# A change to a kernel

A Trainium2 kernel in raw Bass. Each change is traced through the code before it is run; then its result is given, and at the end why.

## The inputs

From the reference program:

~~~python
D_MODEL = 2048
BATCH = 1
SEQ = 256
DEPTH = 2
HEAD_DIM = 128
A_HEADS = 6
A_HALF = HEAD_DIM // 2
A_WIDTH = A_HEADS * HEAD_DIM
B_HEADS = 6
B_WIDTH = B_HEADS * HEAD_DIM
B_Q_RANK = 512
B_KV_RANK = 256
IDX_HEADS = 16
IDX_DIM = 64
TOPK_MAX = 256
C_GROUPS = 4
C_GROUP_DIM = 128
C_WIDTH = C_GROUPS * C_GROUP_DIM
CHUNK = 128
MIX_WIDTH = A_WIDTH + B_WIDTH + C_WIDTH
IN_SIZES = (A_WIDTH, A_WIDTH, A_WIDTH, B_Q_RANK, B_KV_RANK, IDX_DIM, IDX_HEADS, C_WIDTH, C_WIDTH)
IN_COLS = sum(IN_SIZES)
MEM_LEN = 256
X_HEADS = 4
X_DIM = 128
FFN_HIDDEN = ((-(-8 * D_MODEL // 3) + 255) // 256) * 256
REL_BUCKETS = 32
REL_MAX_DIST = 128
REL_HEADS = A_HEADS + B_HEADS
Q_BLOCK = 128
EPS = 1e-6
DEPTH_2 = 1
HEAD_DIM_2 = 64
N_Q_HEADS = D_MODEL // 128
N_KV_HEADS = 4
Q_PER_KV = N_Q_HEADS // N_KV_HEADS
ATTN_W = N_Q_HEADS * HEAD_DIM_2
KV_W = N_KV_HEADS * HEAD_DIM_2
WINDOW = 128
BLOCK = 128
SSM_W = D_MODEL // 2
GROUP = 16
N_GROUPS = SSM_W // GROUP
STATE = 64
NORM_EPS = 1e-6
def setup_inputs(seed=0):
    out = dict(first_inputs(seed))
    for name, value in second_inputs(seed + 1).items():
        if name != "x":
            out[name + "_2"] = value
    return out
def setup_inputs(seed=0):
    import zlib
    import numpy as np
    out = dict(_drawn_inputs(seed))
    spreads = {}
    factors = {'c_ln_g': 2.932,
     'c_ln_b': 6.368,
     'norm_w_2': 8.0,
     'q_norm_w_2': 8.0,
     'k_norm_w_2': 8.0,
     'sinks_2': 8.0,
     'A_re_2': 64.0,
     'A_im_2': 64.0,
     'log_dt_2': 64.0,
     'B_re_2': 64.0,
     'B_im_2': 64.0,
     'C_re_2': 64.0,
     'C_im_2': 64.0,
     'b_glu_2': 53.093}
    for name, (base, spread) in spreads.items():
        noise = np.random.default_rng([zlib.crc32(name.encode()), seed]).standard_normal(out[name].shape)
        drawn = base * np.exp(spread * noise) if base else spread * noise
        out[name] = __import__('jax').numpy.asarray(drawn.astype(out[name].dtype))
    for name, factor in factors.items():
        out[name] = (out[name] * factor).astype(out[name].dtype)
    return out
~~~

## The kernel

This version passes the check below. Parts that the changes do not touch are left out, as marked.

~~~python
import math
from contextlib import ExitStack
import concourse.bass as bass
import numpy as np
from concourse import mybir
F32 = mybir.dt.float32
F32R = mybir.dt.float32r
ALU = mybir.AluOpType
ACT = mybir.ActivationFunctionType
AX = mybir.AxisListType
P = 128
D = 2048
KD = D // P
T = 256
NT = T // P
# ... lines 16 to 24 left out
W = 512
SLOTS = 4
WSLOT = KU * W
PACKED = ("va1",)
class Group:
    def __init__(self, name, kchunks, width, form, unit, index):
# ... lines 31 to 34 left out
        self.units = kchunks // self.ku
        self.parity, self.turn = index % 2, index // 2
        self.end = unit + self.units
# ... lines 38 to 45 left out
NJ = FF // W
# ... lines 47 to 57 left out
LAYER = [("cq", KD, W, "T"), ("ckv", KD, 336, "T"), ("qk0", KD, W, "C"), ("qi0", 4, W, "C"), ("uv1", 2, 256, "T"),
# ... lines 59 to 61 left out
LAYER = list(halves(LAYER, FOLDED))
# ... lines 63 to 70 left out
LG, LU = plan(LAYER)
# ... lines 72 to 84 left out
SECOND += [("end", 0, W, "T")] if len(SECOND) % 2 else []
# ... lines 86 to 91 left out
    units = [("unit", g, n) for g in groups for n in range(g.units)]
# ... lines 93 to 190 left out
STP = numbered(STURNS + ([] if len(STURNS) % 2 == 0 else ["end"]))
HIS = {n: i for i, n in enumerate(["bq", "bkv", "xV0", "xV1"] + [f"h{j}" for j in range(NJ)])}
COUNTS = {"unit": (LU, 48, MU), "acc": (LN // 2, 6, len(START) // 2), "turn": (NTP, 2, len(MTP)),
          "turn2": (NTP // 2, 1, len(MTP) // 2),
          "hi": (len(HIS), 2, 0), "gated": (NJ, 2, 0), "raw": (16 * LU // SLOTS, 16 * 48 // SLOTS, 16 * MU // SLOTS),
          "norm": (3 * NT, 0, NT)}
def hold(eng, semaphore, value, passed):
    eng.wait_ge(semaphore, value)
    eng.sem_inc(passed, 1)
# ... lines 200 to 202 left out
    def n(self, kind, count):
        per, step, before = COUNTS[kind] if isinstance(kind, str) else (kind, 0, 0)
        if self.layer is None:
            return count
        value = self.layer * per + (before + count)
        return value if self.turn is None or not step else self.turn * step + value
PC, _at = {}, 0
for _name, _n in [("mix_pre_g", KD), ("x_pre_g", KD), ("f_pre_g", KD), ("cq_g", 4),
                  ("ckv_g", 2), ("sub_g", 1), ("neg_lam_init", 1), ("one_minus_lam_init", 1), ("c_w", 4 * P)]:
    PC[_name] = slice(_at, _at + _n)
# ... lines 213 to 215 left out
for _name, _n in [("ln_g", W), ("ln_b", W), ("b_s", W), ("lam", 256)]:
    BR[_name] = slice(_at, _at + _n)
# ... lines 218 to 220 left out
for _name, _n in [("norm_w", KD), ("mem_g", L * KD), ("q_w", 1), ("k_w", 1), ("b_glu", KD), ("skip", NCT),
                  ("A_re", 32), ("A_im", 32), ("log_dt", 32), ("halves", 2)]:
    SC[_name] = slice(_at, _at + _n)
# ... lines 224 to 227 left out
def build(nc, stream, x, mem, x_cols, mem_cols, params, rows, post_g, sparams, sinks, onehot, rel, b_rows, c_pack, out,
          toep_scratch, mem_scratch, turn_scratch, map_scratch, b_scratch, u_scratch):
    ctx = ExitStack()
    with ctx:
# ... lines 232 to 256 left out
        gpost = sb("gpost", [P, D])
# ... lines 258 to 351 left out
        sr = [at_offset(f"sr{n}", r_at + 4096 * n, [P, 4, T]) for n in range(2)]
        st = at_offset("st", r_at + 8192, [P, 4, T])
        b_part = at_offset("b_part", m_at + 25600, [96, 8, 64])
        assert m_at + 27648 <= bias_at + (HA + HB) * T * 4
        b_stack = at_offset("b_stack", r_at + 12288, [96, 2, 4, P], F32R)
        u_stack = at_offset("u_stack", r_at + 16384, [96, 4, T], F32R)
        u_half = [at_offset(f"u_half{n}", m_at + 16384 + 4096 * n, [P, 4, T], F32R) for n in range(2)]
        zs = at_offset("zs", r_at + 24576, [P, 8, T])
        prh = at_offset("prh", r_at, [P, 8, T], F32R)
        prl = at_offset("prl", r_at + 8192, [P, 8, T], F32R)
        acc = [ctx.enter_context(nc.psum_tensor(f"acc{n}", [P, NT, W], F32)) for n in range(2)]
        tp = [ctx.enter_context(nc.psum_tensor(f"tp{n}", [P, 4, T], F32)) for n in range(2)]
        accC = [a[:, :, :].rearrange("p a (b t) -> p (a b) t", t=T) for a in acc]
        def sem(name):
            return ctx.enter_context(nc.semaphore(name))
        raw_loaded = [sem(f"raw_loaded{s}") for s in range(SLOTS)]
        hi_done = sem("hi_done")
        split_done = sem("split_done")
        out_first = sem("out_first")
# ... lines 371 to 377 stand in the diff
        q_second = sem("q_second")
        unit_used = sem("unit_used")
        acc_read = [sem(f"acc_read{n}") for n in range(2)]
        tp_full = sem("tp_full")
        tp_read = [sem(f"tp_read{n}") for n in range(2)]
        const_ready = sem("const_ready")
        start_loaded = sem("start_loaded")
        toep_full = sem("toep_full")
        toep_copied = sem("toep_copied")
        toep_moved = sem("toep_moved")
        toep_spread = sem("toep_spread")
        bias_loaded = sem("bias_loaded")
        bias_ready = sem("bias_ready")
        x_loaded = sem("x_loaded")
        mem_loaded = [sem(f"mem_loaded{q}") for q in range(5)]
        mem_rows = [sem(f"mem_rows{t}") for t in range(NT)]
        xT_loaded = sem("xT_loaded")
        mem_pair = sem("mem_pair")
        mem_half = sem("mem_half")
# ... lines 397 to 402 left out
        gpost_loaded = sem("gpost_loaded")
# ... lines 404 to 406 left out
        h_quads = sem("h_quads")
# ... lines 408 to 411 left out
        first_tile = sem("first_tile")
# ... lines 413 to 516 left out
        def flat(tensor):
            names = " ".join("abcd"[:len(tensor.shape) - 1])
            return tensor[tuple(slice(None) for _ in tensor.shape)].rearrange(f"p {names} -> p ({names})")
# ... lines 520 to 530 left out
        def see_turn(eng, pos, turn):
            eng.wait_ge(tp_full, pos.n("turn", turn + 1))
# ... lines 533 to 535 left out
        def see_group(eng, pos, g):
            eng.wait_ge(unit_used, pos.n("unit", g.end + SLOTS))
            return (acc if g.form == "T" else accC)[g.parity]
        def qk_part(name):
            first = 4 * int(name[2]) + 2 * "ab".index(name[3])
            return (QA if first < HA else kaT)[:, first % HA:first % HA + 2, :]
        def after_group(eng, pos, g):
            eng.wait_ge(acc_read[g.parity], pos.n("acc", g.turn + 2))
        passed = sem("passed")
# ... lines 545 to 572 left out
        def _(sp):
            def load_mem(n, first, final):
                sp.dma_start(memT[:, first:final, :].rearrange("p c t -> p (c t)"), mem_cols[:, first * T:final * T])\
# ... lines 576 to 581 left out
            with sp.Fori(1, (MU + L * LU + SU) // SLOTS) as i:
# ... lines 583 to 597 left out
        def _(pe):
            def product(pos, g, a_h, a_l, only=None, quad_ready=None, unit_ready=None, also_read=None,
                        chunk_ready=None, begin=0):
                a = (acc if g.form == "T" else accC)[g.parity]
                for n in range(begin, g.units) if only is None else (only,):
# ... lines 603 to 612 left out
                    for k in range(g.ku):
# ... lines 614 to 616 left out
                        first, final = c == 0, c == g.kchunks - 1
                        high, low = part_of(hi[s], g, k), part_of(lo[s], g, k)
                        if g.form == "T":
                            for t in range(NT):
                                o = a[:, t, 0:g.width]
                                ah, al = a_h[:, c, t * P:(t + 1) * P], a_l[:, c, t * P:(t + 1) * P]
                                nc.tensor.matmul(o, ah, high, start=first, stop=False)
                                nc.tensor.matmul(o, ah, low, start=False, stop=False)
                                last = nc.tensor.matmul(o, al, high, start=False, stop=final)
                        elif g.form == "F":
                            for b in range(g.blocks):
                                wh, wl = high[:, b * P:(b + 1) * P], low[:, b * P:(b + 1) * P]
                                nc.tensor.matmul(a[:, 2 * b:2 * b + 2, :], wh, xhl[:, c, :, :], start=first, stop=False,
# ... lines 630 to 632 left out
                        else:
                            for b in range(g.blocks):
                                o = a[:, b, :]
                                wh, wl = hi[s][:, k, b * P:(b + 1) * P], lo[s][:, k, b * P:(b + 1) * P]
                                nc.tensor.matmul(o, wh, a_h[:, c, :], start=first and b % 2 == 0, stop=False,
# ... lines 638 to 658 left out
            def last_product(pos, g, a_h, a_l, also_read=None):
# ... lines 660 to 663 left out
                for t in range(NT):
# ... lines 665 to 681 left out
                    if t == 0:
                        last.then_inc(first_tile, 1)
# ... lines 684 to 700 left out
            def transposes(pos, turn, blocks, begins=True, ends=True):
# ... lines 702 to 704 left out
                if ends:
                    last.then_inc(tp_full, 1)
# ... lines 707 to 724 left out
            def raw_start(pos, k, tag, turns, g):
# ... lines 726 to 728 left out
                by_tile = g.form == "T"
                def tile(o, q, t, chunks=range(4)):
                    for c in chunks:
                        last = nc.tensor.transpose(o[:, c, t * P:(t + 1) * P],
                                                   h[:, t, (4 * q + c) * P:(4 * q + c + 1) * P], ident[:, :])
                    return last
                def quad(q):
                    o = take_turn(pe, pos, turns[f"{tag}{q}"])
                    for t in range(NT):
                        pe.wait_ge(h_quads, pos.n(24, 8 * k + 2 * q + t + 1))
                        last = tile(o, q, t)
                    last.then_inc(tp_full, 1)
# ... lines 741 to 746 left out
                def tile_rest(c, t):
                    s, k_ = (g.unit + c // KU) % SLOTS, c % KU
                    pe.wait_ge(tile_low, pos.n(24, 8 * k - 8 + 4 * t + c + 1))
                    return nc.tensor.matmul(a[:, t, :], xl[:, c, t * P:(t + 1) * P], hi[s][:, k_, :],
                                            start=False, stop=False)
                def whole_unit(n):
                    s = (g.unit + n) % SLOTS
                    pe.wait_ge(split_done, pos.n("unit", g.unit + n + 1 + SLOTS))
                    for c in range(n * KU, n * KU + KU):
                        pe.wait_ge(tile_high, pos.n(24, 8 * k - 8 + 2 * c + 2))
                        for b in range(g.blocks):
                            cols = slice(b * P, (b + 1) * P)
                            nc.tensor.matmul(a[:, b, :], hi[s][:, c % KU, cols], xh[:, c, :],
                                             start=c == 0 and b % 2 == 0, stop=False, skip_group_check=True)
                            nc.tensor.matmul(a[:, b, :], lo[s][:, c % KU, cols], xh[:, c, :], start=False, stop=False,
                                             skip_group_check=True)
                    for c in range(n * KU, n * KU + KU):
                        pe.wait_ge(tile_low, pos.n(24, 8 * k - 8 + 2 * c + 2))
                        for b in range(g.blocks):
                            last = nc.tensor.matmul(a[:, b, :], hi[s][:, c % KU, b * P:(b + 1) * P], xl[:, c, :],
                                                    start=False, stop=False, skip_group_check=True)
                    last.then_inc(unit_used, 1)
                def second_tile():
                    pe.wait_ge(h_first, pos.n(3, k))
                    tile(first, 0, 1, (0, 1)).then_inc(tp_early, 1)
                    pe.wait_ge(h_quads, pos.n(24, 8 * k + 3))
                    tile(first, 0, 1, (2, 3)).then_inc(tp_full, 1)
                first, second = [take_turn(pe, pos, turns[f"{tag}{q}"]) for q in (0, 1)]
                pe.wait_ge(acc_read[g.parity], pos.n("acc", g.turn + 1))
                if k:
                    pe.wait_ge(out_squares, pos.n(15, 5 * (k - 1) + 3))
                stay_warm(g.parity, src, before)
                pe.wait_ge(h_quads, pos.n(24, 8 * k + 1))
                tile(first, 0, 0).then_inc(tp_early, 1)
                pe.wait_ge(h_quads, pos.n(24, 8 * k + 2))
                tile(second, 1, 0)
                stay_warm(g.parity, src, between)
                if by_tile:
                    for c in range(4):
                        if c % KU == 0:
                            pe.wait_ge(split_done, pos.n("unit", g.unit + c // KU + 1 + SLOTS))
                        tile_chunk(c, 0)
                    for c in range(4):
                        if c == 2:
                            second_tile()
                        tile_rest(c, 0)
                    pe.wait_ge(h_quads, pos.n(24, 8 * k + 4))
                    tile(second, 1, 1).then_inc(tp_full, 1)
                    for c in range(4):
                        tile_chunk(c, 1)
                    for c in range(4):
                        last = tile_rest(c, 1)
                        if c % KU == KU - 1:
                            last.then_inc(unit_used, 1)
                else:
                    second_tile()
                    stay_warm(g.parity, src, behind)
                    whole_unit(0)
                    pe.wait_ge(h_quads, pos.n(24, 8 * k + 4))
                    tile(second, 1, 1).then_inc(tp_full, 1)
                    whole_unit(1)
                def chunk_ready(c):
                    q = c // 4
                    if c % 4 == 0:
                        pe.wait_ge(x_half, pos.n(12, 4 * k + q + 1))
                    elif c % 4 == 2:
                        after_turn(pe, pos, turns[f"{tag}{q}"])
                    if c in (6, 9):
                        quad(q + 1)
                return chunk_ready
            def given_rows(pos):
                pe.sem_inc(tp_full, 4)
                def unit_ready(n):
                    if n % 2 == 0:
                        pe.wait_ge(x_half, pos.n(12, n // 2 + 1))
                    else:
                        after_turn(pe, pos, LTP[f"pre{n // 2}"])
                return unit_ready
# ... lines 825 to 860 left out
            for layer in range(L):
# ... lines 862 to 864 left out
                for step, *at in MIX:
# ... lines 866 to 890 left out
                    elif step == "ix":
# ... lines 892 to 896 left out
                        for hh in range(4):
                            g, half = 4 * b + hh, slice(64 * (hh % 2), 64 * (hh % 2) + 64)
# ... lines 899 to 901 left out
                        last.then_inc(tp_full, 1)
                    elif step == "bL":
# ... lines 904 to 913 left out
                        last.then_inc(tp_full, 1)
                    elif step == "aL":
# ... lines 916 to 921 left out
                        for hh in range(2):
                            for m in range(2):
                                half = slice(64 * m, 64 * m + 64)
# ... lines 925 to 927 left out
                        last.then_inc(tp_full, 1)
# ... lines 929 to 933 left out
                    elif step == "bV":
# ... lines 935 to 944 left out
                        last.then_inc(tp_full, 1)
                    elif step == "aV":
# ... lines 947 to 959 left out
                        last.then_inc(tp_full, 1)
# ... lines 961 to 966 left out
                    elif step == "c":
# ... lines 968 to 975 left out
                        last.then_inc(tp_full, 1)
# ... lines 977 to 983 left out
                for i in range(NT):
# ... lines 985 to 994 left out
                    last.then_inc(tp_full, 1)
                values = acc[LG["xq"].parity]
                for i in range(NT):
# ... lines 998 to 1007 left out
                    last.then_inc(tp_full, 1)
# ... lines 1009 to 1052 left out
            for step, *at in SMIX:
# ... lines 1054 to 1068 left out
                elif step == "wL":
# ... lines 1070 to 1075 left out
                    for r in range(4):
                        half = slice(64 * (r % 2), 64 * (r % 2) + 64)
# ... lines 1078 to 1080 left out
                    last.then_inc(tp_full, 1)
# ... lines 1082 to 1086 left out
                elif step == "wV":
# ... lines 1088 to 1098 left out
                    last.then_inc(tp_full, 1)
                elif step == "inputs":
# ... lines 1101 to 1107 left out
                    last.then_inc(tp_full, 1)
                elif step == "outputs":
# ... lines 1110 to 1118 left out
                    last.then_inc(tp_full, 1)
# ... lines 1120 to 1141 left out
        class Splitter:
            LEAD = SLOTS - 1
            def __init__(self, split):
                self.split, self.next = split, 0
            def ahead(self, pos, g, limit=LU + SLOTS):
                while self.next < min(g.end + self.LEAD, limit):
                    self.split(pos, self.next)
                    self.next += 1
            def before(self, pos, g, n, limit):
                while self.next < min(g.unit + n + 1 + self.LEAD, limit):
                    self.split(pos, self.next)
                    self.next += 1
            def new_layer(self):
                self.next -= LU
        @block.scalar
        def _(act):
# ... lines 1158 to 1175 left out
            def fold_out(pos, g, out):
                units.ahead(pos, g, SU if pos.layer == L else LU + SLOTS)
                a = see_group(act, pos, g).rearrange("p (b m) t -> p b m t", m=2)
                nc.scalar.activation(out, a[:, :, 1, :], ACT.Copy).then_inc(fold_half, 1)
            def squares_in(pos, src, branch=None):
                for t in range(NT):
                    act.drain()
                    if branch is not None:
                        hold(act, h_quads, pos.n(24, 8 * branch + 7 + t), passed)
                    nc.scalar.activation(junk[:, :], src[:, t, :], ACT.Square,
                                         accum_out=ss[:, t:t + 1]).then_inc(in_squares, 1)
            def across_high(pos, tag, turns, gain, g):
                for q in range(4):
                    if q >= 2:
                        units.before(pos, g, 2 * q - 4, g.end)
# ... lines 1191 to 1197 left out
            def raw_norm(pos, k, tag, turns, gain, g):
                o = tp[turns[f"{tag}0"] % 2]
                if g.form == "T":
                    for t in range(NT):
                        part = slice(t * P, (t + 1) * P)
                        act.wait_ge(tp_early, pos.n(6, 2 * k - 1 + t))
# ... lines 1204 to 1206 left out
                            nc.scalar.activation(xh[:, c, part], o[:, c, part], ACT.Copy, scale=gain(c))\
                              .then_inc(tile_high, 1)
                        if t == 0:
                            units.before(pos, g, -1, g.end)
                else:
                    units.before(pos, g, -1, g.end)
                    act.wait_ge(tp_early, pos.n(6, 2 * k))
                    for c in range(4):
                        if c == 2:
                            see_turn(act, pos, turns[f"{tag}0"])
                        nc.scalar.activation(xh[:, c, :], o[:, c, :], ACT.Copy, scale=gain(c)).then_inc(tile_high, 2)
                for q in range(1, 4):
                    units.before(pos, g, 2 * q - 2, g.end)
                    o = see_turn(act, pos, turns[f"{tag}{q}"])
                    for c in range(4):
                        last = nc.scalar.activation(xh[:, 4 * q + c, :], o[:, c, :], ACT.Copy, scale=gain(4 * q + c))
                        if c % 2:
                            last.then_inc(x_pair, 1)
                squares_in(pos, h, k)
# ... lines 1226 to 1238 stand in the diff
                        hold(act, acc_read[g.parity], pos.n("acc", g.turn + 2), passed)
                    for t in range(NT):
                        if added and n == 2 and t == 0:
                            hold(act, y_third, pos.n(1, 1), passed)
                        elif added and n == 2:
                            hold(act, acc_read[g.parity], pos.n("acc", g.turn + 2), passed)
                        if added and n == 3:
                            hold(act, y_half, pos.n(2, t + 1), passed)
                        elif not added and n == 3 and t == 1:
                            see_group(act, pos, g)
                        elif not added and n < 3 and t == 1:
                            hold(act, y_taken, pos.n(6, 3 * branch + n + 1), passed)
                        act.drain()
                        last = nc.scalar.activation(junk[:, 0:W], y[:, t, n * W:(n + 1) * W] if added else a[:, t, :],
# ... lines 1253 to 1260 stand in the diff
                        last.then_inc(out_squares, 1)
            def exps(pos, n, k, heads):
                S = P * (PAIRS[k][0] + 1)
                act.wait_ge(max_ready, n)
                for c in range(heads):
                    z = lg[k % 2][:, c, 0:S]
                    last = nc.scalar.activation(z, z, ACT.Exp, bias=nmx[k % 2][:, c:c + 1],
                                                accum_out=sm[k % 2][:, c:c + 1])
                last.then_inc(exp_ready, 1)
            act.dma_start(spar[:, :], sparams).then_inc(par2_loaded, 16)
            act.dma_start(relt[:, :], rel).then_inc(start_loaded, 16)
            act.dma_start(oneh[:, :], onehot).then_inc(start_loaded, 16)
            pos = Pos(None)
            act.wait_ge(const_ready, 1)
            nc.scalar.activation(small[:, 253:254], ident[:, 0:1], ACT.Copy)
            act.wait_ge(par2_loaded, 16)
            mem_g = lambda l, c: spar[:, SC["mem_g"].start + l * KD + c:SC["mem_g"].start + l * KD + c + 1]
            for q in range(4):
                if q:
# ... lines 1280 to 1363 left out
            for layer in range(L):
                pos = Pos(layer)
                hold(act, par_loaded, pos.n(32, 32), passed)
# ... lines 1367 to 1370 left out
                if layer == 0:
                    units.before(pos, LG["cq"], 2, LU + SLOTS)
                act.wait_ge(memkv_stored, 16)
                for step, *at in MIX:
                    if step == "unit":
                        units.before(pos, *at, LU + SLOTS)
                    elif step == "out":
# ... lines 1378 to 1389 left out
                        if name in ("cua", "cub"):
# ... lines 1391 to 1393 left out
                            else:
# ... lines 1395 to 1397 left out
                                units.before(pos, LG["wo0"], 1, LU + SLOTS)
# ... lines 1399 to 1406 left out
                    elif step == "latents":
                        for name in ("cq", "ckv"):
                            hold(act, acc_read[LG[name].parity], pos.n("acc", LG[name].turn + 2), passed)
# ... lines 1410 to 1464 left out
                    elif step == "mix":
                        n = at[0]
                        s = MIX_ORDER.index(n)
                        if n == 3:
                            units.before(pos, LG["wo0"], 2, LU + SLOTS)
# ... lines 1470 to 1538 left out
                if layer < L - 1:
# ... lines 1540 to 1542 left out
                    units.next = LG[f"down{NJ - 4}_3"].end + units.LEAD
                    for j in (NJ - 2, NJ - 1):
                        hidden(pos, j)
                else:
                    act.dma_start(craw[:, :, :, :].rearrange("p m s w -> p (m s w)"), c_pack).then_inc(craw_loaded, 16)
                    for j in range(1, NJ):
# ... lines 1549 to 1554 left out
                        if makes:
                            if c == 0:
                                act.wait_ge(maps_made, 1)
                            for half in range(2):
                                units.before(pos, LG[f"gate{j}"], 2 * half, LU + SLOTS)
# ... lines 1560 to 1568 left out
                        if makes:
                            cos_, sin_ = made[c % 2][:, 0, :, :], made[c % 2][:, 1, :, :]
                            units.before(pos, LG[f"up{j}"], 3, LU + SLOTS)
# ... lines 1572 to 1578 left out
                            units.before(pos, LG[f"up{j}"], 5, LU + SLOTS)
# ... lines 1580 to 1583 left out
                            units.before(pos, LG[f"up{j}"], 6, LU + SLOTS)
# ... lines 1585 to 1588 left out
                        if j == NJ - 1:
                            units.before(pos, LG[f"up{j}"], 3, LU + SLOTS)
                            act.wait_ge(b_loaded, 16)
                            nc.scalar.activation(b_half[0][:, :], b_raw[:, :], ACT.Copy).then_inc(b_high, 1)
                            units.before(pos, LG[f"up{j}"], 6, LU + SLOTS)
# ... lines 1594 to 1604 left out
                squares_out(pos, 2, [LG[f"down{NJ - 1}_{n}"] for n in range(4)], added=True)
# ... lines 1606 to 1644 left out
            for step, *at in SMIX:
# ... lines 1646 to 1748 left out
                elif step == "ys_high":
                    n = at[0]
                    half = slice(4 * n, 4 * n + 4)
# ... lines 1752 to 1779 left out
        def _(dve):
# ... lines 1781 to 1787 left out
            def norm(pos, k, tag, turns, gain, src, g, keep=None):
# ... lines 1789 to 1792 left out
                units.before(pos, g, -1, g.end)
                for q in range(4):
                    if q >= 2:
                        units.before(pos, g, 2 * q - 4, g.end)
                    dve.wait_ge(x_hi, pos.n("hi", HIS.get(f"{tag}{q}", q) + 1))
                    o = tp[turns[f"{tag}{q}"] % 2]
                    if keep is not None:
                        nc.vector.tensor_copy(keep[:, 4 * q:4 * q + 4, :], o[:, :, :])
                    for c in range(4):
                        last = nc.vector.scalar_tensor_tensor(xl[:, 4 * q + c, :], o[:, c, :], gain(4 * q + c),
                                                              xh[:, 4 * q + c, :].bitcast(F32), ALU.mult, ALU.subtract)
                    last.then_inc(tp_read[turns[f"{tag}{q}"] % 2], 1)
            def gains(n):
                return gpost[:, n * W:(n + 1) * W].unsqueeze(1).to_broadcast([P, NT, W])
            def branch_out(pos, k, groups, add=False):
                def first_sums():
                    dve.wait_ge(out_squares, pos.n(15, 5 * k + 3))
                    nc.vector.tensor_reduce(psum_, pss[:, :, 0:3], AX.X, ALU.add)
                    dve.drain()
                    nc.vector.tensor_scalar(psum_, psum_, EPS, None, ALU.add).then_inc(out_sums, 1)
                for n, g in enumerate(groups):
                    if n == 3:
                        if not add:
                            units.before(pos, g, g.units + 1 - units.LEAD, LU + SLOTS)
# ... lines 1817 to 1825 stand in the diff
                    part = y[:, :, n * W:(n + 1) * W]
                    row_gain = gpost[:, n * W:(n + 1) * W]
                    if n == 0:
                        dve.wait_ge(gpost_loaded, pos.n(48, 16 * (k + 1)))
                    if not add and n < 3:
                        nc.vector.tensor_tensor(part[:, 1, :], a[:, 1, :], row_gain, ALU.mult).then_inc(y_taken, 1)
                        dve.wait_ge(first_squares, pos.n(6, 3 * k + n + 1))
                        nc.vector.tensor_tensor(part[:, 0, :], a[:, 0, :], row_gain, ALU.mult)\
                          .then_inc(acc_read[g.parity], 1)
                    elif not add:
                        dve.wait_ge(out_squares, pos.n(15, 5 * k + 4))
                        nc.vector.tensor_tensor(part[:, 0, :], a[:, 0, :], row_gain, ALU.mult)
                        dve.drain()
                        dve.wait_ge(out_roots, pos.n(6, 2 * k + 1))
                        add_first_tile()
                        dve.wait_ge(out_squares, pos.n(15, 5 * k + 5))
                        nc.vector.tensor_tensor(part[:, 1, :], a[:, 1, :], row_gain, ALU.mult)\
# ... lines 1843 to 1858 stand in the diff
                        dve.wait_ge(out_roots, pos.n(6, 2 * k + 1))
                        add_first_tile()
            def add_first_tile():
                for q in (0, 1):
                    cols = slice(q * W, (q + 1) * W)
                    nc.vector.scalar_tensor_tensor(h[:, 0, cols], y[:, 0, cols], prs[:, 0:1], h[:, 0, cols],
                                                   ALU.mult, ALU.add).then_inc(h_quads, 1)
            def add_quad(q):
                cols = slice(q * W, (q + 1) * W)
                for t in range(NT):
                    nc.vector.scalar_tensor_tensor(h[:, t, cols], y[:, t, cols], prs[:, t:t + 1], h[:, t, cols],
                                                   ALU.mult, ALU.add).then_inc(h_quads, 1)
            def raw_norm(pos, k, tag, turns, gain, g, add=False):
                o = tp[turns[f"{tag}0"] % 2]
                def low(c, part, high):
# ... lines 1874 to 1898 stand in the diff
                for q in range(1, 4):
                    o = tp[turns[f"{tag}{q}"] % 2]
                    for c in range(4):
                        if c % 2 == 0:
                            dve.wait_ge(x_pair, pos.n(18, 6 * k) + 2 * q + c // 2 + 1)
                        last = nc.vector.scalar_tensor_tensor(xl[:, 4 * q + c, :], o[:, c, :], gain(4 * q + c),
                                                              xh[:, 4 * q + c, :].bitcast(F32), ALU.mult, ALU.subtract)
                        if c == 1:
                            last.then_inc(x_half, 1)
# ... lines 1908 to 1921 stand in the diff
                dve.drain()
                nc.vector.tensor_scalar(nmx[k % 2][:, 0:heads], mx[k % 2][:, 0:heads], -scale, None, ALU.mult)\
                  .then_inc(max_ready, 1)
            def folded(pos, g, out, rows):
                a = see_group(dve, pos, g).rearrange("p (b m) t -> p b m t", m=2)
                dve.wait_ge(fold_half, pos.n(8, FOLDS[g.name] + 1))
                nc.vector.tensor_tensor(out, out, a[:, :, 0, :], ALU.add).then_inc(acc_read[g.parity], 1)
                dve.drain()
                return nc.vector.tensor_tensor(out, out, rows[:, :].unsqueeze(1).to_broadcast([P, 2, T]), ALU.mult)
            def gate_c(pos, n):
                dve.wait_ge(cu_ready, pos.n(2, n + 1))
                part = mixT[:, 12 + 2 * n:14 + 2 * n, :]
                return nc.vector.tensor_tensor(part, part, lg[0][:, 2 * n:2 * n + 2, :], ALU.mult)
            dve.sem_inc(split_done, SLOTS)
            for n in range(2):
                dve.sem_inc(acc_read[n], 1)
                dve.sem_inc(tp_read[n], 1)
            pos = Pos(None)
            dve.wait_ge(par2_loaded, 16)
# ... lines 1941 to 2036 left out
            dve.sem_inc(h_quads, 8)
            units.next -= MU
            for layer in range(L):
# ... lines 2040 to 2052 left out
                for step, *at in MIX:
                    if step == "unit":
                        units.before(pos, *at, LU + SLOTS)
# ... lines 2056 to 2105 left out
                    elif step == "top":
                        i, first, final = at
                        S = P * (i + 1)
                        if first == 0:
                            hold(dve, score_masked, pos.n(2, i + 1), passed)
                        for n in range(first, final):
# ... lines 2112 to 2212 left out
                    elif step == "out" and at[0][:2] == "cu":
# ... lines 2214 to 2218 left out
                        if n:
                            units.before(pos, LG["wo0"], 1, LU + SLOTS)
                            gate_c(pos, 1).then_inc(gated_c, 1)
                    elif step == "mix":
                        n = at[0]
                        s = MIX_ORDER.index(n)
                        if n == 3:
                            units.before(pos, LG["wo0"], 2, LU + SLOTS)
# ... lines 2227 to 2238 left out
                def x_maxima(i, m):
# ... lines 2240 to 2243 left out
                    pair = slice(2 * m, 2 * m + 2)
# ... lines 2245 to 2249 left out
                def x_rows(i, m):
# ... lines 2251 to 2254 left out
                    pair = slice(2 * m, 2 * m + 2)
# ... lines 2256 to 2275 left out
                def across(pos, j):
                    dve.wait_ge(x_hi, pos.n("hi", HIS[f"h{j}"] + 1))
                    o = tp[LTP[f"h{j}"] % 2]
                    high, low = (h2h, h2l) if j == NJ - 1 else (hTh, hTl)
                    nc.vector.tensor_tensor(low[:, :, :], o[:, :, :], high[:, :, :].bitcast(F32), ALU.subtract)\
# ... lines 2281 to 2306 left out
                if layer < L - 1:
# ... lines 2308 to 2315 left out
                    units.next = LG[f"down{NJ - 4}_3"].end + units.LEAD
                    for j in (NJ - 2, NJ - 1):
                        hidden(pos, j)
                else:
                    def make_maps(part):
                        gain = [ssm[:, 1 + m, :].unsqueeze(2).to_broadcast([P, 4 * NCT, 32]) for m in range(2)]
                        first, other = ctmp[0][:, :, :], ctmp[1][:, :, :]
# ... lines 2323 to 2329 left out
                        if part == 1:
                            dve.drain()
                            nc.vector.tensor_tensor(maps[:, 0, :, :], first, other, ALU.subtract)
                        if part == 4:
                            nc.vector.scalar_tensor_tensor(maps[:, 1, :, :], first, -1.0, other, ALU.mult, ALU.subtract)\
                              .then_inc(maps_made, 1)
                    for j in range(1, NJ):
                        c = j - 2
                        g = LG[f"gate{j}"]
                        if j == 1:
                            for part in range(5):
                                units.before(pos, g, part, LU + SLOTS)
                                make_maps(part)
                        elif c < NCT:
                            units.before(pos, g, 3, LU + SLOTS)
# ... lines 2345 to 2347 left out
                            units.before(pos, g, 4, LU + SLOTS)
# ... lines 2349 to 2352 left out
                            units.before(pos, g, 5, LU + SLOTS)
# ... lines 2354 to 2358 left out
                        if j == NJ - 1:
                            units.before(pos, LG[f"up{j}"], 4, LU + SLOTS)
# ... lines 2361 to 2428 left out
            for step, *at in SMIX:
# ... lines 2430 to 2532 left out
                elif step == "ys":
                    n = at[0]
                    half = slice(4 * n, 4 * n + 4)
# ... lines 2536 to 2593 left out
            dve.wait_ge(first_tile, pos.n(3, 1))
# ... lines 2595 to 2599 left out
        def _(pool):
# ... lines 2601 to 2611 left out
            for t in range(NT):
                hold(pool, in_squares, t + 1, passed)
# ... lines 2614 to 2627 left out
            def load_biases(first, final):
                pool.wait_ge(toep_spread, 16)
                for b in range(first, final):
                    pool.wait_ge(unit_used, MU + 5 + 3 * b + SLOTS)
                    load_bias(b)
            for layer in range(L):
                pos = Pos(layer)
                def load_gain(k):
                    if k:
                        pool.wait_ge(h_quads, pos.n(24, 8 * k + 8))
# ... lines 2638 to 2640 left out
                    pool.dma_start(gpost[:, :], post_g[at:at + 1, :].to_broadcast([P, D]))\
                        .then_inc(gpost_loaded, 16)
                def norm(k):
                    for t in range(NT):
                        hold(pool, in_squares, pos.n("norm", NT * k + t + 1), passed)
                        roots(rs[:, t:t + 1], ss[:, t:t + 1], 1.0 / D, 1, in_roots)
                def norm_out(k):
                    hold(pool, out_sums, pos.n(3, k + 1), passed)
                    for t in range(NT):
                        hold(pool, out_squares, pos.n(15, 5 * k + 4 + t), passed)
# ... lines 2651 to 2655 left out
                hold(pool, par_loaded, pos.n(32, 32), passed)
# ... lines 2657 to 2661 left out
                hold(pool, lat_squares, pos.n(1, 1), passed)
# ... lines 2663 to 2668 left out
                for i in range(NT):
                    hold(pool, dots_used, pos.n(8, 4 * i + 4), passed)
# ... lines 2671 to 2678 left out
                hold(pool, oa_squares, pos.n(2, 1), passed)
                roots(ors[:, 0:HA], oss[:, 0:HA], 1.0 / P, HA, oa_roots)
                hold(pool, v_stats, pos.n(1, 1), passed)
                roots(vrs, vmv[:, :, 1], 1.0, 2, v_roots)
                hold(pool, oa_squares, pos.n(2, 2), passed)
                roots(ors[:, HA:2 * HA], oss[:, HA:2 * HA], 1.0 / P, HA, oa_roots)
                see_turn(pool, pos, LTP["c"])
                pool.wait_ge(memkv_stored, 16)
                pool.dma_start(flat(kmT), mem_scratch[layer:layer + 1, :, 0:4 * T].rearrange("l p w -> (l p) w"))\
                    .then_inc(memkv_loaded, 16)
                pool.dma_start(flat(vm), mem_scratch[layer:layer + 1, :, 4 * T:8 * T].rearrange("l p w -> (l p) w"))\
                    .then_inc(memkv_loaded, 16)
                load_gain(0)
                norm_out(0)
                norm(1)
                load_gain(1)
                norm_out(1)
                norm(2)
                load_gain(2)
                if layer + 1 < L:
# ... lines 2699 to 2710 stand in the diff
                pool.wait_ge(in_squares, pos.n("norm", t + 1))
                roots(rs[:, t:t + 1], ss[:, t:t + 1], 1.0 / D, 1, in_roots)
            pool.dma_start(sink[:, :], sinks.to_broadcast([P, NQ])).then_inc(sink_loaded, 16)
            nc.gpsimd.memset(window[:, :], 0.0)
            pool.drain()
            nc.gpsimd.affine_select(out=window[:, 0:P], in_=window[:, 0:P], compare_op=ALU.is_gt, fill=NEG, base=0,
                                    pattern=[[1, P]], channel_multiplier=-1)
            nc.gpsimd.affine_select(out=window[:, P:T], in_=window[:, P:T], compare_op=ALU.is_ge, fill=NEG, base=0,
                                    pattern=[[-1, P]], channel_multiplier=1).then_inc(window_ready, 1)
            pool.wait_ge(b_stored, 32)
            pool.wait_ge(q_squares, 1)
            roots(qrs[:, 0:32], qss[:, 0:32], 1.0 / 64, 32, q_roots)
            pool.wait_ge(q_squares, 2)
            roots(qrs[:, 32:40], qss[:, 32:40], 1.0 / 64, 8, q_roots)
def bucket_rows():
    n = np.maximum(T - 1 - np.arange(TOEP), 0)
    nf = np.maximum(n, 1).astype(np.float32)
    large = 16 + (np.log(nf / np.float32(16)) / np.float32(math.log(8.0)) * 16).astype(np.int32)
    bucket = np.where(n < 16, n, np.minimum(large, 31))
# ... lines 2730 to 2786 left out
def second_blocks(a):
# ... lines 2788 to 2794 left out
    for n in range(4):
        cols = slice(n * W, (n + 1) * W)
# ... lines 2797 to 2857 left out
~~~

## The check

Each version is built for the chip and then run in the instruction-level simulator with its race detector on. The run must end, and the outputs must be finite and agree with the reference within bounds. A version can fail by a data race, a semaphore race, a deadlock, NaN or inf, wrong values, a read of memory that it has not written, or a refusal by the build. The simulator fills memory that was never written with NaN and refuses most reads of bytes that still belong to an earlier tile.

## Change 1, to the kernel above

~~~diff
--- before.py
+++ after.py
@@ -371,7 +371,6 @@
         fold_half = sem("fold_half")
         h_first = sem("h_first")
         tp_early = sem("tp_early")
-        y_gained = sem("y_gained")
         tile_high = sem("tile_high")
         tile_low = sem("tile_low")
         q_first = sem("q_first")
@@ -1226,13 +1225,14 @@
             def squares_out(pos, branch, groups, added=False):
                 for n, g in enumerate(groups):
                     a = acc[g.parity]
-                    if n == 3:
-                        units.before(pos, g, g.units + (not added) - units.LEAD, LU + SLOTS)
-                        act.wait_ge(first_tile, pos.n(3, branch + 1))
-                    elif added and n == 2:
-                        units.before(pos, g, g.units - 2, LU + SLOTS)
+                    if added and n:
+                        units.before(pos, g, (0, g.units, g.units, 0)[n], LU + SLOTS)
+                    elif n == 3:
+                        units.before(pos, g, g.units + 1 - units.LEAD, LU + SLOTS)
                     else:
                         units.ahead(pos, g)
+                    if n == 3:
+                        act.wait_ge(first_tile, pos.n(3, branch + 1))
                     if not added and n < 3:
                         see_group(act, pos, g)
                     elif added and n < 2:
@@ -1253,8 +1253,6 @@
                                                     ACT.Square, scale=D ** -0.5, accum_out=pss[:, t, n:n + 1])
                         if n == 3:
                             last.then_inc(out_squares, 1)
-                            if t == 0 and added:
-                                units.before(pos, g, g.units + 1 - units.LEAD, LU + SLOTS)
                         elif not added and t == 0:
                             last.then_inc(first_squares, 1)
                     if n < 3:
@@ -1817,9 +1815,7 @@
                             first_sums()
                         dve.wait_ge(first_tile, pos.n(3, k + 1))
                     else:
-                        if add and n == 2:
-                            units.before(pos, g, g.units - 2, LU + SLOTS)
-                        else:
+                        if not add or n < 2:
                             units.ahead(pos, g)
                         see_group(dve, pos, g)
                     a = acc[g.parity]
@@ -1843,16 +1839,19 @@
                           .then_inc(acc_read[g.parity], 1)
                     elif n < 2:
                         nc.vector.tensor_tensor(part, part, a[:, :, :], ALU.add).then_inc(acc_read[g.parity], 1)
+                        if n == 1:
+                            units.before(pos, g, g.units, LU + SLOTS)
                         dve.wait_ge(out_squares, pos.n(15, 5 * k + n + 1))
                         nc.vector.tensor_tensor(part, part, gains(n), ALU.mult)
                     elif n == 2:
                         nc.vector.tensor_tensor(part[:, 0, :], part[:, 0, :], a[:, 0, :], ALU.add).then_inc(y_third, 1)
                         nc.vector.tensor_tensor(part[:, 1, :], part[:, 1, :], a[:, 1, :], ALU.add)\
                           .then_inc(acc_read[g.parity], 1)
+                        units.before(pos, g, g.units - 1, LU + SLOTS)
                     else:
                         nc.vector.tensor_tensor(part[:, 0, :], part[:, 0, :], a[:, 0, :], ALU.add).then_inc(y_half, 1)
                         first_sums()
-                        units.before(pos, g, g.units - units.LEAD, LU + SLOTS)
+                        units.before(pos, g, 0, LU + SLOTS)
                         see_group(dve, pos, g)
                         nc.vector.tensor_tensor(part[:, 1, :], part[:, 1, :], a[:, 1, :], ALU.add).then_inc(y_half, 1)
                         dve.drain().then_inc(acc_read[g.parity], 1)
@@ -1874,25 +1873,33 @@
                     dve.wait_ge(tile_high, pos.n(24, 8 * k - 8 + high))
                     return nc.vector.scalar_tensor_tensor(xl[:, c, part], o[:, c, part], gain(c),
                                                           xh[:, c, part].bitcast(F32), ALU.mult, ALU.subtract)
+                def gained(n, t):
+                    part = y[:, t, n * W:(n + 1) * W]
+                    nc.vector.tensor_tensor(part, part, gpost[:, n * W:(n + 1) * W], ALU.mult)
                 by_tile = g.form == "T"
+                if add:
+                    gained(2, 0)
                 if by_tile:
-                    for c in range(4):
-                        if c == 2:
-                            units.before(pos, g, -2, g.end)
-                        low(c, slice(0, P), 2 * (c // 2) + 2).then_inc(tile_low, 1)
+                    for c in (0, 1):
+                        low(c, slice(0, P), c + 1).then_inc(tile_low, 1)
                 dve.drain()
                 dve.wait_ge(out_roots, pos.n(6, 2 * k))
                 for n in range(2):
                     cols = slice(n * W // 2, (n + 1) * W // 2)
                     nc.vector.scalar_tensor_tensor(h[:, 1, cols], y[:, 1, cols], prs[:, 1:2], h[:, 1, cols],
                                                    ALU.mult, ALU.add).then_inc((h_first, h_quads)[n], 1)
+                if by_tile:
+                    for c in (2, 3):
+                        low(c, slice(0, P), c + 1).then_inc(tile_low, 1)
                 nc.vector.scalar_tensor_tensor(h[:, 1, W:2 * W], y[:, 1, W:2 * W], prs[:, 1:2], h[:, 1, W:2 * W],
                                                ALU.mult, ALU.add).then_inc(h_quads, 1)
+                if add:
+                    gained(2, 1)
                 for c in range(4):
                     if by_tile:
-                        low(c, slice(P, 2 * P), 4 + 2 * (c // 2) + 2).then_inc(tile_low, 1)
+                        low(c, slice(P, 2 * P), 4 + c + 1).then_inc(tile_low, 1)
                     else:
-                        low(c, slice(0, 2 * P), 4 * (c // 2) + 4).then_inc(tile_low, 2)
+                        low(c, slice(0, 2 * P), 2 * c + 2).then_inc(tile_low, 2)
                 dve.drain().then_inc(tp_read[turns[f"{tag}0"] % 2], 1)
                 dve.sem_inc(x_half, 1)
                 units.before(pos, g, -1, g.end)
@@ -1908,14 +1915,15 @@
                     last.then_inc(tp_read[turns[f"{tag}{q}"] % 2], 1)
                     units.before(pos, g, q - 1 if q < 3 else 2 * q, g.end)
                     if q == 1:
+                        add_quad(2)
                         if add:
-                            dve.wait_ge(y_gained, pos.n(2, 1) - 2)
-                        add_quad(2)
+                            gained(3, 0)
                     if q < 3:
                         units.before(pos, g, q, g.end)
-                    if q == 1:
-                        if add:
-                            dve.wait_ge(y_gained, pos.n(2, 2) - 2)
+                    if q == 2 and add:
+                        gained(3, 1)
+                        dve.drain()
+                    if q == 1 + add:
                         add_quad(3)
             def maxima(k, src, heads, S, scale):
                 nc.vector.tensor_reduce(mx[k % 2][:, 0:heads], src, AX.X, ALU.max)
@@ -2699,12 +2707,6 @@
                     after_turn(pool, pos, LTP["fpre3"])
                     load_parameters((layer + 1) * P, layer + 1)
                 norm_out(2)
-                hold(pool, gpost_loaded, pos.n(48, 48), passed)
-                for n in (2, 3):
-                    for t in range(NT):
-                        part = y[:, t, n * W:(n + 1) * W]
-                        last = nc.gpsimd.tensor_tensor(part, part, gpost[:, n * W:(n + 1) * W], ALU.mult)
-                    last.then_inc(y_gained, 1)
             pos = Pos(L)
             pool.wait_ge(h_quads, pos.n(24, 8))
             for t in range(NT):
~~~

### Trace

1. Diff in order.
 - `y_gained` is removed.
 - `squares_out`: `units.before` targets for the added branch change, and the split after the n=3, t=0 square goes.
 - `branch_out`: DVE splits move (new calls at n=1 and n=2, and `units.before(pos, g, 0, ...)` at n=3).
 - `raw_norm` on DVE: new `gained(n, t)` reads `y` and `gpost` and writes `y`. `low` thresholds on `tile_high` go from pair values to per-chunk values. For form T, chunks 2 and 3 of tile 0 move behind the `h_first`/`h_quads` increments, and one `units.before(pos, g, -2, g.end)` goes.
 - Quad loop: `add_quad(3)` moves to q=2 when `add`, and the waits on `y_gained` go.
 - Pool: the gain multiplies of y columns 2W to 4W go, with `hold(pool, gpost_loaded, ...)`.

2. `y_gained`: the printed waits (two on DVE) and increments (the Pool loop) all leave together. No printed use remains.

3. Does `gained(2, t)` overwrite y while ACT still squares it? `first_sums` in the n=3 branch has `dve.wait_ge(out_squares, pos.n(15, 5 * k + 3))`. Groups 0 to 2 give one increment each at their last square, so both tiles of group 2 have been read. For `gained(3, t)`, DVE has waited `out_roots` at `pos.n(6, 2 * k)`. The added call has k=0 in the next layer's position, as the old `pos.n(2, 1) - 2` shows, so this value is all six roots of the finished layer. Pool made those after `hold(pool, out_squares, pos.n(15, 5 * k + 4 + t), passed)` for t=0 and 1. ACT's reads are done.

4. Same-engine order on y. The Trainium skill's VectorE page warns that a back-to-back read-after-write is not safe by queue order.
 - Group 3's tile 1 add is followed by `dve.drain().then_inc(acc_read...)`, before `gained`.
 - `gained(2, 0)` has the plain `dve.drain()` after it.
 - `gained(2, 1)` has the drain that increments `tp_read` before `add_quad(2)`.
 - `gained(3, 0)` and `gained(3, 1)` have the new drain before `add_quad(3)`.

5. Is `gpost` still loaded when read? DVE waited `gpost_loaded` at 16(k+1)=48 for branch 2, n=0. The next load into `gpost` is the next layer's `load_gain(0)`, issued on Pool after `hold(pool, v_stats, ...)` and `see_turn(pool, pos, LTP["c"])`. The latter needs next-layer matmuls fed by this normalisation, including its quad 3, whose `h` comes from `add_quad(3)`. That read precedes the load. Operands are SBUF of equal shape [P, 512], which DVE takes.

6. Splits. `before(g, n)` reaches unit g.unit + n + 4. For the non-added path, n=3 calls `before` with g.units+1-3, reaching g.end+2, so the removed `-2` call (reach g.unit+2 of the next group) does nothing if that group follows directly. For the added path, n=3 reaches g.unit+4. If the down groups have two units, that is again g.end+2, so the PE's first two units are split before `raw_norm`. The down group's unit count lies in left-out lines. With two units, the newest unit is g3.end+1, whose slot was held by g3.unit-1, a unit of group 2 already waited for. No cycle appears.

7. Semaphore totals. Form T: ACT adds 1 to `tile_high` per chunk and tile, 8 in all. `low` waits 1, 2, 3, 4 and then 5, 6, 7, 8. Otherwise ACT adds 2 per chunk, and `low` waits 2, 4, 6, 8. `tile_low` also totals 8. Each threshold names ACT's own chunk c, so `xh` is written before it is read.

8. Banks of `tp`: `[P, 4, T]` F32 has chunks of 1024 bytes, so chunks 0 and 1 share one 2 KiB bank and chunks 2 and 3 the next. The question is why the old threshold was `2 * (c // 2) + 2`. It made DVE wait until ACT had finished both chunks of a bank.

 Now run form C for c=0. ACT's `nc.scalar.activation(xh[:, c, :], o[:, c, :], ...)` for c=0 adds 2. DVE's `low(0, ...)` is released at 2 and reads `o[:, 0, :]`. ACT goes on to c=1 and reads `o[:, 1, :]` in the same bank and the same partitions. Nothing holds ACT back: its next wait is `see_turn` at c=2. The same happens for c=2 and 3. In form T, `low(0)` is released at 1 while ACT reads `o[:, 1, 0:P]`.

 The Trainium skill's PSUM page says two engines on one bank and quadrant collide, reads against reads included. The kernel guards this elsewhere: `y_taken`/`first_squares` keep ACT and DVE on different tiles of `acc`, and `x_pair` releases DVE a pair at a time.

9. Form T, moved chunks. DVE now runs `low(0)`, `low(1)`, drain, the update of columns 0:256 (`h_first`), the update of 256:512 (`h_quads` to 8k+3), and only then `low(2)`, `low(3)` on tile 0, reading `o[:, 2:4, 0:P]`, bank 1. PE, at c==2 of its `tile_rest` loop, calls `second_tile()` before waiting for `tile_low` 3. It waits `h_quads` at 8k+3, then `tile(first, 0, 1, (2, 3))` writes `o[:, 2:4, P:2P]`, also bank 1.

 Is there a line that makes PE wait for `low(3)`? The waits before that write are `h_first`, `h_quads` 8k+3, `split_done`, and `tile_low` up to 2, all reached before `low(2)` is issued. The write and read are unordered in one bank, at disjoint columns. Previously all four lows and a drain came before `h_first`. ACT's tile 0 reads of chunks 2 and 3 lost the same cover, since DVE formerly waited for `tile_high` 4 before `h_first`.

10. Chunk 0/1 of tile 1: PE writes bank 0 after `h_first`, behind `low(1)` and a drain, and `low(1)` waited for ACT's count 2. That one stays ordered.

11. Weighing: the y and gpost hand-over to DVE is ordered, and no deadlock shows. The finer thresholds let DVE and ACT read one bank of `tp` with nothing between them at every `raw_norm`, and in form T PE writes a bank that DVE still reads. The first is met at the first branch's `raw_norm`. The forecast is a race report for a PSUM bank conflict.

Verdict before the run: it fails with a data race (chance of passing: 9 in 100).

### Result

The version failed with a data race.

~~~text
PsumBankConflict: PSUM bank conflict (core 0): DVE READ(tp1) and the earlier Activation READ(tp1) both use PSUM bank 6, partitions 0-31, and nothing orders them: the earlier instruction is Activation instruction #346 and engine DVE is only synchronized with Activation instructions through #345.
Prior Instruction I-14485 : ACT Activation out=[dt.float32r@xhl_62_set+512:[[8192, 128], [1, 256]]] in=[dt.float32@tp1_set+256:[[1024, 128], [1, 256]], 0, dt.float32@par_65_set+17:[[569, 128], [1, 1]], 0] func=ActivationFunctionType.Copy  update:S[tile_high]+=2
Current Instruction I-18977 : DVE TensorScalarPtr out=[dt.float32r@xhl_62_set+256:[[8192, 128], [1, 256]]] in=[dt.float32@tp1_set:[[1024, 128], [1, 256]], dt.float32@par_65_set+16:[[569, 128], [1, 1]], dt.float32@xhl_62_set:[[8192, 128], [1, 256]]] op0=AluOpType.mult reverse0=False op1=AluOpType.subtract reverse1=False apply_transpose=False is_tensor_scalar_addr=False is_scalar_tensor_tensor=True is_tensor_tensor_scan=False negate_second_output=False  update:S[tile_low]+=2
~~~

## Trying a fix

Steps 8 and 9 found it. The message shows step 8's form C case in bank 6: Activation #346 reads tp1 at +256, chunk 1, while DVE, released at 2, reads chunk 0. Pair thresholds are needed, and form T's chunks 2 and 3 must precede the second h_quads update.

~~~diff
--- before.py
+++ after.py
@@ -1882,14 +1882,14 @@
                 if by_tile:
                     for c in (0, 1):
-                        low(c, slice(0, P), c + 1).then_inc(tile_low, 1)
+                        low(c, slice(0, P), 2).then_inc(tile_low, 1)
                 dve.drain()
                 dve.wait_ge(out_roots, pos.n(6, 2 * k))
                 for n in range(2):
                     cols = slice(n * W // 2, (n + 1) * W // 2)
+                    if by_tile and n:
+                        for c in (2, 3):
+                            low(c, slice(0, P), 4).then_inc(tile_low, 1)
                     nc.vector.scalar_tensor_tensor(h[:, 1, cols], y[:, 1, cols], prs[:, 1:2], h[:, 1, cols],
                                                    ALU.mult, ALU.add).then_inc((h_first, h_quads)[n], 1)
-                if by_tile:
-                    for c in (2, 3):
-                        low(c, slice(0, P), c + 1).then_inc(tile_low, 1)
                 nc.vector.scalar_tensor_tensor(h[:, 1, W:2 * W], y[:, 1, W:2 * W], prs[:, 1:2], h[:, 1, W:2 * W],
                                                ALU.mult, ALU.add).then_inc(h_quads, 1)
@@ -1898,7 +1898,7 @@
                 for c in range(4):
                     if by_tile:
-                        low(c, slice(P, 2 * P), 4 + c + 1).then_inc(tile_low, 1)
+                        low(c, slice(P, 2 * P), 4 + 2 * (c // 2) + 2).then_inc(tile_low, 1)
                     else:
-                        low(c, slice(0, 2 * P), 2 * c + 2).then_inc(tile_low, 2)
+                        low(c, slice(0, 2 * P), 4 * (c // 2) + 4).then_inc(tile_low, 2)
                 dve.drain().then_inc(tp_read[turns[f"{tag}0"] % 2], 1)
                 dve.sem_inc(x_half, 1)
~~~

Each `low` now waits until ACT has read both chunks of its bank. In form T, chunks 2 and 3 are read before the `h_quads` increment that lets PE write that bank, while `h_first` still goes out ahead of them. Counts are unchanged, and ACT's tile 0 reads need nothing from PE's second tile, so no cycle appears. The remaining risk is a hidden fault in the moved splits or the `gpost` hand-over. Chance of passing: 82 in 100.

The patched version passed the check.

The run confirms that the two hunks together pass the check; the patched version was not run on a chip. Neither run reported step 9's overlap, so that it needed the form T edits rests on the code. The patch cures both faults. It takes back the finer `tile_high` thresholds, and of the move of chunks 2 and 3 of tile 0 it takes back the part that put them behind the update of columns 256:512. That update raises `h_quads` to 8k+3; it is the second update of the `for n in range(2)` loop but the first in `raw_norm` to raise `h_quads`, so the words "second h_quads update" before the run are loose. A PE wait for `tile_low` to count `low(3)` of tile 0, made in form T only and before `tile(first, 0, 1, (2, 3))`, could have kept that move. In the other arm `low(3)` needs ACT's `xh` of chunk 3 from both tiles, so a wait for that `low(3)` at the same place would never end there.

## Why change 1 failed

The rule is on the Trainium skill's PSUM page: two engines on one bank and quadrant must be ordered, reads against reads included. Before the change, `4 * (c // 2) + 4` in the non-T arm, and `2 * (c // 2) + 2` in form T, made DVE wait for both chunks of a bank. For form T's second fault, the rule covers a PE write beside a DVE read too, at disjoint columns; there the lows and the drain before `h_first` gave the order.

On a chip the fault shows where the two reads overlap in time: ScalarE-read with VectorE-read on one bank and quadrant, issued so that the streams overlap, raised `PSUM_COLLISION` on 20 of 20 executes, and colliding readers mostly got wrong data.

The trace in hindsight. Step 8 decided it: it ran c=0 of the non-T arm and found DVE released at 2 with ACT still to read chunk 1, the reported pair.

Step 9's second fault, PE's write beside DVE's reads of chunks 2 and 3, does not appear in the message. The step's list of PE's waits is incomplete: `tile_chunk(2, 0)` and `tile_chunk(3, 0)`, whose body is left out, also come before `second_tile()`. If they wait for ACT's `xh` chunks, ACT's reads of chunks 2 and 3 stay ordered before the write; DVE's do not. In the patched version `low` for those chunks waits for `tile_high` 4 and comes before the second update's `h_quads` increment, on which `second_tile()` waits at 8k+3, so both engines' reads precede the write.

The patched version keeps the y and gpost hand-over of steps 3 to 5 and the splits of step 6, which had rested on a left-out unit count; in the simulator no race or deadlock came of them.

To carry over. When a semaphore threshold on a PSUM tile is made finer, convert chunks to bytes and check that every access by another engine to the same 2 KiB bank and quadrant is still ordered against the access that the count releases, by that count or by another wait. When reads are moved behind an increment, check which later access to the bank by another engine that increment was releasing.
